# Front phase of the hybrid block reworked: RMS statistics from row-major x, the fourth SSM input tile computed before normalisation, and the S5 chain started later

A Trainium2 kernel in Tile, reviewed for correctness before it was run.

## The reference

~~~python
import jax, jax.numpy as jnp
from jax import lax
import numpy as np
D_MODEL = 1024
BATCH = 1
SEQ = 1024
DEPTH = 1
CONV_WIDTH = D_MODEL
CONV_SIZE = 31
SSM_WIDTH = D_MODEL // 2
SSM_GROUP = 16
SSM_GROUPS = SSM_WIDTH // SSM_GROUP
SSM_STATE = 64
DT_MIN = 0.001
DT_MAX = 0.1
RMS_EPS = 1e-6
LN_EPS = 1e-5
IN_SPLITS = (2 * CONV_WIDTH, CONV_WIDTH, SSM_WIDTH, SSM_WIDTH, D_MODEL, D_MODEL)
IN_WIDTH = sum(IN_SPLITS)
IN_OFFSETS = [int(v) for v in np.cumsum(IN_SPLITS)[:-1]]
kernel_name = "hybrid_conformer_conv_s5_gated_block"
def rms_norm(x, g):
    xf = x.astype(jnp.float32)
    y = xf * lax.rsqrt(jnp.mean(xf * xf, axis=-1, keepdims=True) + RMS_EPS)
    return (y * g.astype(jnp.float32)).astype(x.dtype)
def layer_norm(x, g, b):
    xf = x.astype(jnp.float32)
    mu = jnp.mean(xf, axis=-1, keepdims=True)
    xc = xf - mu
    var = jnp.mean(xc * xc, axis=-1, keepdims=True)
    y = xc * lax.rsqrt(var + LN_EPS) * g.astype(jnp.float32) + b.astype(jnp.float32)
    return y.astype(x.dtype)
def causal_depthwise_conv(u, w, b):
    c = u.shape[-1]
    y = lax.conv_general_dilated(
        u, w[:, None, :].astype(u.dtype), window_strides=(1,),
        padding=[(CONV_SIZE - 1, 0)],
        dimension_numbers=("NWC", "WIO", "NWC"),
        feature_group_count=c)
    return y + b
def s5_mimo(u, lam_re, lam_im, log_dt, b_re, b_im, c_re, c_im, d):
    bsz, length, _ = u.shape
    f32 = jnp.float32
    uf = u.astype(f32).reshape(bsz, length, SSM_GROUPS, SSM_GROUP)
    dt = jnp.exp(log_dt.astype(f32))[:, None]
    lr = lam_re.astype(f32)
    li = lam_im.astype(f32)
    mag = jnp.exp(lr * dt)
    ar = mag * jnp.cos(li * dt)
    ai = mag * jnp.sin(li * dt)
    den = lr * lr + li * li
    zr = ((ar - 1.0) * lr + ai * li) / den
    zi = (ai * lr - (ar - 1.0) * li) / den
    br = b_re.astype(f32)
    bi = b_im.astype(f32)
    bbar_re = zr[..., None] * br - zi[..., None] * bi
    bbar_im = zr[..., None] * bi + zi[..., None] * br
    bu_re = jnp.einsum("blgh,gph->blgp", uf, bbar_re)
    bu_im = jnp.einsum("blgh,gph->blgp", uf, bbar_im)
    a_re = jnp.broadcast_to(ar, bu_re.shape)
    a_im = jnp.broadcast_to(ai, bu_re.shape)
    def combine(e1, e2):
        a1r, a1i, b1r, b1i = e1
        a2r, a2i, b2r, b2i = e2
        return (a2r * a1r - a2i * a1i,
                a2r * a1i + a2i * a1r,
                a2r * b1r - a2i * b1i + b2r,
                a2r * b1i + a2i * b1r + b2i)
    _, _, s_re, s_im = lax.associative_scan(combine, (a_re, a_im, bu_re, bu_im), axis=1)
    y = (jnp.einsum("blgp,ghp->blgh", s_re, c_re.astype(f32))
         - jnp.einsum("blgp,ghp->blgh", s_im, c_im.astype(f32))
         + d.astype(f32) * uf)
    return y.reshape(bsz, length, SSM_WIDTH).astype(u.dtype)
def hybrid_layer(x, pre_g, w_in, conv_w, conv_b, conv_ln_g, conv_ln_b, w_conv_out,
                 lam_re, lam_im, log_dt, b_re, b_im, c_re, c_im, d,
                 w_glu, b_glu, w_ssm_out, w_out, post_g):
    h = rms_norm(x, pre_g)
    proj = jnp.einsum("bld,de->ble", h, w_in)
    conv_in, z_c, u_s, z_s, g_c, g_s = jnp.split(proj, IN_OFFSETS, axis=-1)
    ca, cb = jnp.split(conv_in, 2, axis=-1)
    cu = ca * jax.nn.sigmoid(cb)
    cu = causal_depthwise_conv(cu, conv_w, conv_b)
    cu = jax.nn.silu(layer_norm(cu, conv_ln_g, conv_ln_b))
    conv_out = jnp.einsum("blc,cd->bld", cu * jax.nn.silu(z_c), w_conv_out)
    y = jax.nn.gelu(s5_mimo(u_s, lam_re, lam_im, log_dt, b_re, b_im, c_re, c_im, d))
    y = y * jax.nn.sigmoid(jnp.einsum("blc,ce->ble", y, w_glu) + b_glu)
    ssm_out = jnp.einsum("blc,cd->bld", y * jax.nn.silu(z_s), w_ssm_out)
    merged = jax.nn.sigmoid(g_c) * conv_out + jax.nn.sigmoid(g_s) * ssm_out
    out = jnp.einsum("bld,de->ble", merged, w_out)
    return x + rms_norm(out, post_g)
def setup_inputs(seed: int = 0) -> dict:
    key = jax.random.key(seed)
    ks = jax.random.split(key, 24)
    f32 = jnp.float32
    nrm = lambda k, shape, scale: jax.random.normal(k, shape, f32) * scale
    L, G, P, H = DEPTH, SSM_GROUPS, SSM_STATE, SSM_GROUP
    n = jnp.arange(P, dtype=f32)
    log_dt = (jnp.log(DT_MIN) + jax.random.uniform(ks[11], (L, G), f32)
              * (jnp.log(DT_MAX) - jnp.log(DT_MIN)))
    return {
        "x": jax.random.normal(ks[0], (BATCH, SEQ, D_MODEL), f32),
        "pre_norm_gain": 1.0 + nrm(ks[1], (L, D_MODEL), 0.05),
        "w_in": nrm(ks[2], (L, D_MODEL, IN_WIDTH), D_MODEL ** -0.5),
        "conv_w": nrm(ks[3], (L, CONV_SIZE, CONV_WIDTH), CONV_SIZE ** -0.5),
        "conv_b": nrm(ks[4], (L, CONV_WIDTH), 0.02),
        "conv_ln_gain": 1.0 + nrm(ks[5], (L, CONV_WIDTH), 0.05),
        "conv_ln_bias": nrm(ks[6], (L, CONV_WIDTH), 0.02),
        "w_conv_out": nrm(ks[7], (L, CONV_WIDTH, D_MODEL), CONV_WIDTH ** -0.5),
        "ssm_lambda_re": -0.5 + nrm(ks[8], (L, G, P), 0.01),
        "ssm_lambda_im": jnp.pi * n + nrm(ks[9], (L, G, P), 0.01),
        "ssm_log_dt": log_dt,
        "ssm_b_re": nrm(ks[12], (L, G, P, H), (2.0 * H) ** -0.5),
        "ssm_b_im": nrm(ks[13], (L, G, P, H), (2.0 * H) ** -0.5),
        "ssm_c_re": nrm(ks[14], (L, G, H, P), (2.0 * P) ** -0.5),
        "ssm_c_im": nrm(ks[15], (L, G, H, P), (2.0 * P) ** -0.5),
        "ssm_d": nrm(ks[16], (L, G, H), 1.0),
        "w_ssm_glu": nrm(ks[17], (L, SSM_WIDTH, SSM_WIDTH), SSM_WIDTH ** -0.5),
        "b_ssm_glu": nrm(ks[18], (L, SSM_WIDTH), 0.02),
        "w_ssm_out": nrm(ks[19], (L, SSM_WIDTH, D_MODEL), SSM_WIDTH ** -0.5),
        "w_out": nrm(ks[20], (L, D_MODEL, D_MODEL), D_MODEL ** -0.5),
        "post_norm_gain": 1.0 + nrm(ks[21], (L, D_MODEL), 0.05),
    }
def reference(x, pre_norm_gain, w_in, conv_w, conv_b, conv_ln_gain, conv_ln_bias, w_conv_out,
              ssm_lambda_re, ssm_lambda_im, ssm_log_dt, ssm_b_re, ssm_b_im, ssm_c_re, ssm_c_im,
              ssm_d, w_ssm_glu, b_ssm_glu, w_ssm_out, w_out, post_norm_gain):
    for l in range(DEPTH):
        x = hybrid_layer(x, pre_norm_gain[l], w_in[l], conv_w[l], conv_b[l], conv_ln_gain[l],
                         conv_ln_bias[l], w_conv_out[l], ssm_lambda_re[l], ssm_lambda_im[l],
                         ssm_log_dt[l], ssm_b_re[l], ssm_b_im[l], ssm_c_re[l], ssm_c_im[l],
                         ssm_d[l], w_ssm_glu[l], b_ssm_glu[l], w_ssm_out[l], w_out[l],
                         post_norm_gain[l])
    return x
_drawn_inputs = setup_inputs
def setup_inputs(seed=0):
    import zlib
    import numpy as np
    out = dict(_drawn_inputs(seed))
    spreads = {}
    factors = {'conv_ln_bias': 4.297,
     'ssm_lambda_re': 8.0,
     'ssm_b_re': 3.612,
     'ssm_b_im': 3.635,
     'ssm_c_re': 3.617,
     'ssm_c_im': 3.573,
     'b_ssm_glu': 8.0}
    for name, (base, spread) in spreads.items():
        noise = np.random.default_rng([zlib.crc32(name.encode()), seed]).standard_normal(out[name].shape)
        drawn = base * np.exp(spread * noise) if base else spread * noise
        out[name] = __import__('jax').numpy.asarray(drawn.astype(out[name].dtype))
    for name, factor in factors.items():
        out[name] = (out[name] * factor).astype(out[name].dtype)
    return out
~~~

## The kernel before

This version passed the check below.

Parts that the change does not touch are left out, as marked.

~~~python
import math
from contextlib import ExitStack
import concourse.bass as bass
import concourse.tile as tile
from concourse import mybir
from concourse._compat import with_exitstack
F32 = mybir.dt.float32
F32R = mybir.dt.float32r
AF = mybir.ActivationFunctionType
ALU = mybir.AluOpType
RMS_EPS = 1e-6
LN_EPS = 1e-5
MAGIC = 12582912.0
E_F32 = 2.7182817459106445
E_FIX = 1.0 - math.log(E_F32)
I2PI = 1.0 / (2.0 * math.pi)
TWO_PI = 6.283185
def _round12(v):
    m, e = math.frexp(v)
    return math.ldexp(round(m * 4096.0) / 4096.0, e)
C1 = _round12(I2PI)
C2 = _round12(I2PI - C1)
C3 = I2PI - C1 - C2
M_CA, M_CB, M_ZC, M_US, M_ZS, M_GC, M_GS = 0, 8, 16, 24, 28, 32, 40
# ... lines 25 to 49 left out
):
    nc = tc.nc
    V, A, G, PE = nc.vector, nc.scalar, nc.gpsimd, nc.tensor
    const = ctx.enter_context(tc.tile_pool(name="const", bufs=1))
    small = ctx.enter_context(tc.tile_pool(name="small", bufs=3))
    xpool = ctx.enter_context(tc.tile_pool(name="xpool", bufs=2))
    tp = ctx.enter_context(tc.tile_pool(name="tp", bufs=NT))
    wp = ctx.enter_context(tc.tile_pool(name="wp", bufs=2))
    ep = ctx.enter_context(tc.tile_pool(name="ep", bufs=2))
    ps = ctx.enter_context(tc.tile_pool(name="ps", bufs=2, space=bass.MemoryType.PSUM))
    gb_scr = nc.dram_tensor("gb_scratch", (8, 128, 1024), F32, kind="Internal").ap()
    zc_scr = nc.dram_tensor("zc_scratch", (8, 128, 1024), F32, kind="Internal").ap()
    us_scr = nc.dram_tensor("us_scratch", (4, 128, 1024), F32, kind="Internal").ap()
    gc_scr = nc.dram_tensor("gc_scratch", (8, 128, 1024), F32, kind="Internal").ap()
    def T(name, dt=F32):
        return tp.tile([128, 1024], dt, tag="T", name=name)
    def PS(name, tag):
        return ps.tile([128, 1024], F32, tag=tag, name=name)
    def f32(t):
        return t.bitcast(F32)
    ident = const.tile([128, 128], F32, name="ident")
    cst = const.tile([128, 4], F32, name="cst")
    chn = const.tile([128, 3, 8], F32, name="chn")
    bgl = const.tile([128, 4], F32, name="bgl")
    cw = const.tile([128, 8, 32], F32, name="cw")
    hs = const.tile([128, 8, 16], F32, name="hs")
    nb1 = const.tile([128, 8], F32, name="nb1")
    b2 = const.tile([128, 8], F32, name="b2")
    mhalf = const.tile([128, 8], F32, name="mhalf")
    halfpi = const.tile([128, 1], F32, name="halfpi")
    iota = const.tile([128, 128], F32, name="iota")
    gcol = const.tile([128, 8], F32, name="gcol")
    lamt = const.tile([128, 3, 32], F32, name="lamt")
    sgn = cst[:, 0:1]
    nsgn = cst[:, 1:2]
    nsgn2pi = cst[:, 2:3]
    xv = x.rearrange("(n t) d -> t n d", t=8)
    ov = out.rearrange("(n t) d -> t n d", t=8)
    V.memset(mhalf, -0.5)
    V.memset(halfpi, math.pi / 2)
    ones = const.tile([128, 1], F32, name="ones")
    V.memset(ones, 1.0)
    xraw = {}
    def load_xt(k):
        xraw[k] = T(f"xt{k}")
        nc.sync.dma_start(out=xraw[k], in_=xt[k])
    wus, wusr = {}, {}
    def us_weights(k2, parts=1):
        wusr[k2] = wp.tile([128, 1024], F32, tag="wraw", name=f"wusr{k2}", bufs=WRAW)
        n = 768 // parts
        for i in range(parts):
            nc.sync.dma_start(out=wusr[k2][:, i * n:(i + 1) * n], in_=w_us[k2][:, i * n:(i + 1) * n])
    def us_split(k2, part, parts):
        if part == 0:
            wus[k2] = (wp.tile([128, 1024], F32R, tag="wh", name=f"wush{k2}", bufs=WHL),
                       wp.tile([128, 1024], F32R, tag="wl", name=f"wusl{k2}", bufs=WHL))
        h, l = wus[k2]
        n = 768 // parts
        s = slice(part * n, (part + 1) * n)
        A.activation(out=h[:, s], in_=wusr[k2][:, s], func=AF.Copy)
        V.tensor_tensor(out=l[:, s], in0=wusr[k2][:, s], in1=f32(h[:, s]), op=ALU.subtract)
        clk.fg(0.95 / parts)
    xh = xpool.tile([128, 8, 1024], F32R, tag="X", name="xh")
    xl = xpool.tile([128, 8, 1024], F32R, tag="X", name="xl")
    ssq8 = const.tile([128, 8], F32, name="ssq8")
    r8t = const.tile([128, 8], F32, name="r8t")
    def x_raw(k):
        A.activation(out=xh[:, k, :], in_=xraw[k], func=AF.Copy, scale=gcol[:, k:k + 1])
        V.scalar_tensor_tensor(out=xl[:, k, :], in0=xraw[k], scalar=gcol[:, k:k + 1], in1=f32(xh[:, k, :]),
                               op0=ALU.mult, op1=ALU.subtract)
        clk.fg(1.28)
    sqs = {}
    def x_square(k):
        sq = T(f"sq{k}")
        A.activation(out=sq, in_=xraw[k], func=AF.Square)
        if k % 4 == 0:
            sqs[k // 4] = sq
        else:
            G.tensor_tensor(out=sqs[k // 4], in0=sqs[k // 4], in1=sq, op=ALU.add)
    def x_sums(rb):
        for t in range(8):
            for i in range(2):
                PE.matmul(rb[:, t:t + 1], lhsT=sqs[i][:, t * 128:(t + 1) * 128], rhs=ones,
                          start=(i == 0), stop=(i == 1))
        V.tensor_scalar(out=ssq8, in0=rb[:, 0:8], scalar1=1.0 / 1024, scalar2=RMS_EPS, op0=ALU.mult, op1=ALU.add)
        G.tensor_tensor(out=r8t, in0=ssq8, in1=mhalf, op=ALU.pow)
    def x_spread(rb):
        for t in range(8):
            PE.matmul(rb[:, t * 128:(t + 1) * 128], lhsT=r8t[:, t:t + 1].to_broadcast([128, 128]), rhs=ident,
                      start=True, stop=True)
        rbc = T("rbc")
        A.activation(out=rbc, in_=rb, func=AF.Copy)
        return rbc
    xnorm = []
    def x_norm_low():
        k, xn = xnorm.pop()
        V.tensor_tensor(out=xl[:, k, :], in0=xn, in1=f32(xh[:, k, :]), op=ALU.subtract)
        clk.fg(1.2)
    def x_norm(k, rbc):
        xn = xraw.pop(k)
        V.scalar_tensor_tensor(out=xn, in0=xn, scalar=gcol[:, k:k + 1], in1=rbc, op0=ALU.mult, op1=ALU.mult)
        A.activation(out=xh[:, k, :], in_=xn, func=AF.Copy)
        clk.fg(1.3)
        if xnorm:
            x_norm_low()
        xnorm.append((k, xn))
    usU = {}
    def us_out(m, p, rbc=None):
        u = T(f"usT{m}")
        if rbc is None:
            A.activation(out=u, in_=p, func=AF.Copy)
        else:
            V.tensor_tensor(out=u, in0=p, in1=rbc, op=ALU.mult)
            clk.fg(1.2)
        nc.sync.dma_start(out=us_scr[m], in_=u)
        usU[m] = T(f"U{m}")
        src = us_scr[m].rearrange("(g h) (t n) -> t h g n", g=8, t=8)
        for t in range(8):
            nc.sync.dma_start(out=usU[m][16 * (7 - t):16 * (8 - t)].rearrange("p (g n) -> p g n", g=8), in_=src[t])
    def sp(name, shape=(128, 32)):
        return const.tile(list(shape), F32, name=name)
    def s5_params(P):
        cnt, scount = [0], [0]
        spar = T("spar")
        def st(name):
            scount[0] += 1
            return spar[:, scount[0] * 32 - 32:scount[0] * 32]
        def nt():
            cnt[0] += 1
            return small.tile([128, 32], F32, tag=f"sp{cnt[0] % 12}", name=f"spt{cnt[0]}", bufs=1)
        def tt(o, a, b, op):
            V.tensor_tensor(out=o, in0=a, in1=b, op=op)
            return o
        ebase2 = st("ebase")
        V.memset(ebase2, E_F32)
        def exp(o, a):
            r = nt()
            for i in range(4):
                g_ = slice(i * 8, i * 8 + 8)
                G.tensor_tensor(out=r[:, g_], in0=ebase2[:, g_], in1=a[:, g_], op=ALU.pow)
                yield 0.0, 1.6
# ... lines 191 to 194 left out
        yield 0.1, 0
        dt, mag = st("dt"), st("mag")
        yield from exp(dt, ldt)
        lrdt = tt(nt(), lr, dt, ALU.mult)
        yield from exp(mag, lrdt)
        th = tt(st("theta"), li, dt, ALU.mult)
        thh_r = const.tile([128, 32], F32R, name="thh")
        V.tensor_copy(thh_r, th)
        thh = f32(thh_r)
        thl = tt(st("thl"), th, thh, ALU.subtract)
        f = st("turnf")
        s = st("turns")
        p1 = nt()
        V.tensor_scalar(out=p1, in0=thh, scalar1=C1, scalar2=None, op0=ALU.mult)
        def rnd(o, a):
            V.tensor_scalar(out=o, in0=a, scalar1=MAGIC, scalar2=MAGIC, op0=ALU.add, op1=ALU.subtract)
# ... lines 211 to 213 left out
        q2 = nt()
        V.tensor_scalar(out=q2, in0=thl, scalar1=C1, scalar2=None, op0=ALU.mult)
        V.scalar_tensor_tensor(out=s, in0=thh, scalar=C2, in1=q2, op0=ALU.mult, op1=ALU.add)
        q3 = nt()
        V.tensor_scalar(out=q3, in0=thh, scalar1=C3, scalar2=None, op0=ALU.mult)
        q4 = nt()
        V.scalar_tensor_tensor(out=q4, in0=thl, scalar=C2, in1=q3, op0=ALU.mult, op1=ALU.add)
# ... lines 221 to 226 left out
        tt(f, f, k3, ALU.subtract)
        ph = tt(st("phi"), f, s, ALU.add)
        phh_r = const.tile([128, 32], F32R, name="phh")
        V.tensor_copy(phh_r, ph)
# ... lines 231 to 233 left out
        t8 = nt()
        V.tensor_scalar(out=t8, in0=phh, scalar1=8.0, scalar2=None, op0=ALU.mult)
        k4 = rnd(nt(), t8)
        tauh = tt(sp("tauh"), t8, k4, ALU.subtract)
        taul = sp("taul")
        V.tensor_scalar(out=taul, in0=phl, scalar1=8.0, scalar2=None, op0=ALU.mult)
        sn = st("sn")
        A.activation(out=sn, in_=ph, func=AF.Sin, scale=TWO_PI)
        ab = st("abphi")
        A.activation(out=ab, in_=ph, func=AF.Abs)
        cs = st("cs")
        A.activation(out=cs, in_=ab, func=AF.Sin, scale=-TWO_PI, bias=halfpi)
        yield 1.6, 1.5
        PR = const.tile([128, 9, 32], F32, name="PR")
        PI = const.tile([128, 9, 32], F32, name="PI")
        sPI = const.tile([128, 9, 32], F32, name="sPI")
        nPR = const.tile([128, 9, 32], F32, name="nPR")
# ... lines 251 to 254 left out
        ta = small.tile([128, 4, 32], F32, tag="pta", name="pta", bufs=1)
        tb = small.tile([128, 4, 32], F32, tag="ptb", name="ptb", bufs=1)
        def cmul(lo, n, by):
            br = PR[:, by:by + 1, :].to_broadcast([128, n, 32])
            bi = PI[:, by:by + 1, :].to_broadcast([128, n, 32])
            xr, xi = PR[:, lo:lo + n, :], PI[:, lo:lo + n, :]
            d = slice(lo + by, lo + by + n)
            a_, b_ = ta[:, 0:n, :], tb[:, 0:n, :]
            tt(a_, xr, br, ALU.mult)
            tt(b_, xi, bi, ALU.mult)
            tt(PR[:, d, :], a_, b_, ALU.subtract)
            tt(a_, xr, bi, ALU.mult)
            tt(b_, xi, br, ALU.mult)
            tt(PI[:, d, :], a_, b_, ALU.add)
        cmul(1, 1, 1)
# ... lines 270 to 273 left out
        yield 1.2, 0
        V.tensor_scalar(out=sPI, in0=PI, scalar1=sgn, scalar2=None, op0=ALU.mult)
        V.tensor_scalar(out=nPR, in0=PR, scalar1=nsgn, scalar2=None, op0=ALU.mult)
        r8 = sp("r8")
        tt(r8, mag, mag, ALU.mult)
# ... lines 279 to 281 left out
        am1 = nt()
        V.tensor_scalar(out=am1, in0=ar, scalar1=1.0, scalar2=None, op0=ALU.subtract)
        d1 = tt(nt(), lr, lr, ALU.mult)
        d2 = tt(nt(), li, li, ALU.mult)
# ... lines 286 to 290 left out
        zr = tt(nt(), n1, n2, ALU.add)
        zr = tt(st("zr"), zr, rden, ALU.mult)
        n1 = tt(nt(), ai, lr, ALU.mult)
        n2 = tt(nt(), am1, li, ALU.mult)
        zi = tt(nt(), n1, n2, ALU.subtract)
        zi = tt(nt(), zi, rden, ALU.mult)
        sz = st("sz")
        V.tensor_scalar(out=sz, in0=zi, scalar1=sgn, scalar2=None, op0=ALU.mult)
        yield 1.5, 0
        bb = T("bb").rearrange("p (r g h) -> p r g h", r=2, g=32)
# ... lines 301 to 312 left out
        tt(bsw, bsw, tmp, ALU.subtract)
        V.tensor_scalar(out=nb1, in0=chn[:, 0, :], scalar1=-1.0, scalar2=None, op0=ALU.mult)
        V.tensor_scalar(out=b2, in0=chn[:, 0, :], scalar1=2.0, scalar2=None, op0=ALU.mult)
        cwv = cw.rearrange("p c (r e) -> p c r e", e=2)
        V.tensor_tensor(out=hs, in0=cwv[:, :, :, 0], in1=cwv[:, :, :, 1], op=ALU.add)
# ... lines 318 to 320 left out
    def s5_quarter(c, P):
        g0 = c * 8
        gs = slice(g0, g0 + 8)
        def v4(t):
            return t.rearrange("p (g j h) -> p g j h", g=8, j=8)
# ... lines 326 to 333 left out
        def pe(f, cost):
            for g in range(8):
                f(g, slice(g * 128, (g + 1) * 128))
            clk.now += cost
        RT = T(f"RT{c}")
        tmp = T(f"tmp{c}")
# ... lines 340 to 344 left out
        yield 1.15, 2.5
        rp = PS(f"rp{c}", "aux")
        pe(lambda g, s: PE.transpose(rp[:, s], RT[:, s], ident), 0.9)
        R = T(f"R{c}")
        A.activation(out=R, in_=rp, func=AF.Copy)
        U = usU[c]
        O1 = T(f"O1_{c}")
# ... lines 352 to 359 left out
        O0 = small.tile([128, 8, 16], F32, tag="O0", name=f"O0_{c}", bufs=1)
# ... lines 361 to 444 left out
    def conv_gate(c, sg, pa):
        ext = ep.tile([128, 3, 7, 132], F32, tag="ext", name=f"ext{c}")
# ... lines 447 to 454 left out
    def conv_taps(c, ext):
# ... lines 456 to 464 left out
        A.activation(out=p1, in_=src(1, 0), func=AF.Identity, scale=cw[:, c, 1:2], bias=nb1[:, c:c + 1])
        A.activation(out=yo, in_=src(2, 0), func=AF.Copy, scale=hs[:, c, 0:1])
        yield 0.0, 2.2
        for r in range(1, 16):
# ... lines 469 to 478 left out
        V.scalar_tensor_tensor(out=ye[:, 0, 1:128], in0=p0[:, 0, 1:128], scalar=b2[:, c:c + 1],
                               in1=p1[:, 3, 0:127], op0=ALU.add, op1=ALU.add)
        V.tensor_scalar(out=ye[:, 0, 0:1], in0=p0[:, 0, 0:1], scalar1=chn[:, 0, c:c + 1], scalar2=None,
                        op0=ALU.add)
        V.tensor_tensor(out=yo, in0=yo, in1=p1, op=ALU.subtract)
        yield 1.1, 0
    conv_left = [8]
    def conv_chain():
        while conv_left[0]:
            if not conv_q:
                yield 0.0, 0.5
                continue
            c, e = conv_q[0]
            for v in conv_taps(c, e):
                yield v
            conv_q.pop(0)
            conv_left[0] -= 1
            clk.add(f"st{c}", ln_stat(c))
            yield 0.0, 0.0
    st8 = const.tile([128, 8, 8, 6], F32, name="st8")
    mv8 = const.tile([128, 8, 2], F32, name="mv8")
    lnr8 = const.tile([128, 2, 8], F32, name="lnr8")
    stat_left, ln_done = [8], [False]
    def ln_stat(c):
        p = PS(f"lnp{c}", "aux")
        for t in range(8):
            PE.transpose(p[:, t * 128:(t + 1) * 128], acc[c][:, t * 128:(t + 1) * 128], ident)
        clk.now += 0.9
        yield 0.0, 2.0
        for t in range(8):
# ... lines 509 to 514 left out
    def zload(c):
        zcr[c] = T(f"zcr{c}")
        nc.sync.dma_start(out=zcr[c], in_=zc_scr[c])
    def ln_chain():
        while stat_left[0]:
# ... lines 520 to 522 left out
        yield 1.6, 0.0
        V.tensor_scalar(out=lnr8[:, 1, :], in0=mv8[:, :, 1], scalar1=LN_EPS, scalar2=None, op0=ALU.add)
        G.tensor_tensor(out=lnr8[:, 0, :], in0=lnr8[:, 1, :], in1=mhalf, op=ALU.pow)
        yield 0.2, 2.0
        V.scalar_tensor_tensor(out=lnr8[:, 1, :], in0=mv8[:, :, 0], scalar=-1.0, in1=lnr8[:, 0, :],
                               op0=ALU.mult, op1=ALU.mult)
        yield 0.2, 0.5
        spread = [PS(f"ln{n}", "aux") for n in "rm"]
        for i, p in enumerate(spread):
            for t in range(8):
                PE.matmul(p[:, t * 128:(t + 1) * 128], lhsT=lnr8[:, i, t:t + 1].to_broadcast([128, 128]),
                          rhs=ident, start=True, stop=True)
        clk.now += 3.6
        zload(0)
        zload(1)
# ... lines 538 to 554 left out
    class Clock:
        def __init__(self):
            self.now = 0.0
            self.dve = 0.0
            self.tasks = []
        def fg(self, cost):
            self.dve = max(self.dve, self.now) + cost
        def run(self, i):
            t = self.tasks[i]
            try:
                cost, delay = next(t[0])
            except StopIteration:
                self.tasks.pop(i)
                return
            start = max(self.dve if cost else 0.0, t[1])
            if cost:
                self.dve = start + cost
            t[1] = start + cost + delay
        def tick(self, dt):
            self.now += dt
            while True:
                for i, t in enumerate(self.tasks):
                    if max(t[1], self.dve) <= self.now:
                        self.run(i)
                        break
                else:
                    return
        def add(self, name, gen):
            self.tasks.append([gen, self.now, name])
        def until(self, name, cond):
            while not cond():
                self.run([t[2] for t in self.tasks].index(name))
    clk = Clock()
    yh, yl, y2h, y2l = {}, {}, {}, {}
    raws, wt = {}, {}
    order = []
    def wsrc(kind, m):
        base = {"cb": M_CB, "ca": M_CA, "gc": M_GC, "gs": M_GS, "zc": M_ZC, "zs": M_ZS, "us": M_US}
        if kind in base:
            return w_in[base[kind] + m], 8
        return {"glu": (w_glu, 4), "so": (w_so, 4), "co": (w_co, 8), "wo": (w_out, 8)}[kind][0][m], \
            {"glu": 4, "so": 4, "co": 8, "wo": 8}[kind]
    rnext, wnext = [0], [0]
    def wload():
        if rnext[0] < len(order):
            u = order[rnext[0]]
            rnext[0] += 1
            src, kt = wsrc(*u)
            raw = wp.tile([128, 1024], F32, tag="wraw", name=f"wr_{u[0]}{u[1]}", bufs=WRAW)
            nc.sync.dma_start(out=raw[:, 0:kt * 128], in_=src)
            raws[u] = (raw, kt)
    def wsplit_h():
        if wnext[0] < len(order):
            u = order[wnext[0]]
            wnext[0] += 1
            raw, kt = raws.pop(u)
            n = kt * 128
            h = wp.tile([128, 1024], F32R, tag="wh", name=f"wh_{u[0]}{u[1]}", bufs=WHL)
            A.activation(out=h[:, 0:n], in_=raw[:, 0:n], func=AF.Copy)
            half[0] = (u, raw, h, n)
    def wsplit_l():
        if half[0]:
            u, raw, h, n = half[0]
            half[0] = None
            l = wp.tile([128, 1024], F32R, tag="wl", name=f"wl_{u[0]}{u[1]}", bufs=WHL)
            V.tensor_tensor(out=l[:, 0:n], in0=raw[:, 0:n], in1=f32(h[:, 0:n]), op=ALU.subtract)
            clk.fg(1.14 * n / 1024)
            wt[u] = (h, l)
            wload()
    half, posts = [None], []
    def post(f):
        posts.append(f)
    def flush():
        while posts:
            posts.pop(0)()
    def js(j):
        return slice(j * 512, (j + 1) * 512)
    def product(name, u, rh, rl, tag="mm"):
        p = PS(name, tag)
        h, l = wt.pop(u)
        kt = wsrc(*u)[1]
        for k in range(kt):
            ks = slice(k * 128, (k + 1) * 128)
            for lhs, rhs, st, sp_ in ((h, rh, k == 0, False), (h, rl, False, False), (l, rh, False, k == kt - 1)):
                for j in range(2):
                    PE.matmul(p[:, js(j)], lhsT=lhs[:, ks], rhs=rhs(k, j), start=st, stop=sp_)
            if kt == 4 and k == 0:
                wsplit_h()
            if k == (1 if kt == 8 else 0):
                flush()
            if kt == 8 and k == 2:
                wsplit_h()
            if k == (4 if kt == 8 else 2):
                wsplit_l()
            clk.tick(1.296)
        return p
    def proj(u, tag="mm"):
        return product(f"p{u[0]}{u[1]}", u, lambda k, j: xh[:, k, js(j)], lambda k, j: xl[:, k, js(j)], tag)
    pairs = [[("cb", c), ("ca", c)] for c in range(8)]
    fill = [("gc", m) for m in range(8)] + [("zc", m) for m in range(8)]
    zs, glu = [("zs", m) for m in range(4)], [("glu", m) for m in range(4)]
    gso = [[("gs", m), ("so", m)] for m in range(8)]
    gc, zc = fill[0:8], fill[8:16]
    seq = [("us", 3)] + pairs[0] + gc[0:1] + pairs[1] + gc[1:8] + pairs[2] + zc[0:2] + pairs[3] + zc[2:4]
    seq += [("yhl", 0)] + glu + zs[0:1] + pairs[4] + zs[1:4] + [("y2", 0)] + pairs[5] + gso[0] + gso[1] + pairs[6]
    seq += gso[2] + gso[3] + pairs[7] + zc[4:6] + gso[4] + zc[6:8] + gso[5] + gso[6] + gso[7][0:1] + [("cu", 0)]
    seq += gso[7][1:2]
    seq += [("co", m) for m in range(8)]
    NOW = ("yhl", "y2", "cu")
    order += [u for u in seq if u[0] not in NOW] + [("wo", k) for k in range(WHL)]
    load_xt(0)
    nc.sync.dma_start(out=gcol, in_=pre_g)
    us_weights(0, 2)
    load_xt(1)
    load_xt(2)
    us_weights(1)
    load_xt(3)
    nc.sync.dma_start(out=lamt, in_=lam)
    nc.sync.dma_start(out=cst, in_=cst_in)
    nc.sync.dma_start(out=ident, in_=ident_in)
    load_xt(4)
    load_xt(5)
    P5 = {}
    P5_ready, s5_done = [False], [False]
    def s5_chain():
        yield from s5_params(P5)
        for c in range(4):
            while not P5_ready[0]:
                yield 0.0, 0.5
            yield from s5_quarter(c, P5)
        for c in range(4):
            yh[c], yl[c] = T(f"yh{c}", F32R), T(f"yl{c}", F32R)
            A.activation(out=yh[c], in_=y32[c], func=AF.Copy)
            V.tensor_tensor(out=yl[c], in0=y32[c], in1=f32(yh[c]), op=ALU.subtract)
            yield 1.15, 0
        s5_done[0] = True
        yield 0.0, 0.0
    bmt = T("bmt").rearrange("p (r g h) -> p r g h", r=2, g=32)
    cmt = T("cmt").rearrange("p (r g h) -> p r g h", r=2, g=32)
    dmt = T("dmt")[0:16, 0:512].rearrange("p (g h) -> p g h", g=32)
    clk.now = clk.dve = 0.0
    usp = {m: PS(f"usp{m}", "aux" if m == 2 else "mm") for m in range(3)}
    for k in range(2):
        x_raw(k)
        us_split(0, k, 2)
    rb = PS("rb", "aux")
    rbc = None
    for k in range(8):
        if k == 0:
            us_weights(2)
            load_xt(6)
            load_xt(7)
        if k == 1:
            nc.sync.dma_start(out=bmt, in_=bmat)
            us_weights(3)
        if k == 2:
            for d_, s_ in ((chn, chan), (cw, conv_w), (iota, iota_in), (bgl, bglu), (cmt, cmat), (dmt, dmat)):
                nc.sync.dma_start(out=d_, in_=s_)
        if k + 2 < 8:
            x_raw(k + 2)
            if k % 2 == 0:
                us_split(k // 2 + 1, 0, 1)
        for k_ in {0: (0, 1, 2), 1: (3,), 2: (4, 5), 3: (6, 7)}.get(k, ()):
            x_square(k_)
        if k == 5:
            for _ in range(WRAW):
                wload()
        h, l = wus[k // 2]
        c0 = (k % 2) * 384
        kk = [slice(c0 + m * 128, c0 + m * 128 + 128) for m in range(3)]
        passes = ((h, xh), (l, xh), (h, xl))
        for n_, (m, i) in enumerate([(m, i) for i in range(3) for m in range(3)]):
            lhs, rhs = passes[i]
            for j in range(2):
                js_ = slice(j * 512, (j + 1) * 512)
                PE.matmul(usp[m][:, js_], lhsT=lhs[:, kk[m]], rhs=rhs[:, k, js_], start=(k == 0 and i == 0),
                          stop=(k == 7 and i == 2))
            if n_ == 4:
                if k == 4:
                    x_sums(rb)
                if k == 5:
                    rbc = x_spread(rb)
                    clk.dve = max(clk.dve, clk.now + 1.5)
                    clk.add('s5', s5_chain())
                for k_ in {6: (0, 1), 7: (2, 3)}.get(k, ()):
                    x_norm(k_, rbc)
                if k == 7:
                    wsplit_h()
                    wsplit_l()
            clk.tick(0.45)
    for k in range(4, 8):
        x_norm(k, rbc)
    us_out(0, usp[0], rbc)
    x_norm_low()
    us_out(1, usp[1], rbc)
    us_out(2, usp[2], rbc)
    P5_ready[0] = True
    clk.add('conv', conv_chain())
    mgh, mgl = {}, {}
    hold, sgs, gbk = {}, {}, {}
    def split(dst_h, dst_l, src):
        A.activation(out=dst_h, in_=src, func=AF.Copy)
        V.tensor_tensor(out=dst_l, in0=src, in1=f32(dst_h), op=ALU.subtract)
        clk.fg(1.15)
    def mul_y(m, t):
        V.tensor_tensor(out=y32[m], in0=y32[m], in1=t, op=ALU.mult)
        clk.fg(1.15)
    def report(s_):
        if VERBOSE:
            print(f"{clk.now:8.1f} dve {clk.dve:8.1f} {s_} conv_left {conv_left[0]} pending {len(conv_q)} s5 {s5_done[0]} ln {ln_done[0]}")
    for u in seq:
        kind, m = u
        report(u)
        if kind == "cb":
            p = proj(u)
            def f(p=p, m=m):
                sg = T(f"sg{m}")
                A.activation(out=sg, in_=p, func=AF.Sigmoid)
                hold["sg"] = sg
        elif kind == "ca":
            p = proj(u)
            def f(p=p, m=m):
                if len(conv_q) == 2:
                    n = conv_left[0]
                    clk.until('conv', lambda: conv_left[0] < n)
                conv_q.append((m, conv_gate(m, hold.pop("sg"), p)))
        elif kind in ("gc", "zc"):
            p = proj(u)
            def f(p=p, m=m, kind=kind):
                t = T(f"{kind}t{m}")
                A.activation(out=t, in_=p, func=AF.Sigmoid if kind == "gc" else AF.Silu)
                nc.sync.dma_start(out=(gc_scr if kind == "gc" else zc_scr)[m], in_=t)
        elif kind == "us":
            p = proj(u, "aux")
            def f(p=p, m=m):
                us_out(m, p)
        elif kind == "yhl":
            clk.until('s5', lambda: s5_done[0])
            continue
        elif kind == "glu":
            p = product(f"pgl{m}", u, lambda k, j: yh[k][:, js(j)], lambda k, j: yl[k][:, js(j)])
            def f(p=p, m=m):
                t = T(f"glt{m}")
                A.activation(out=t, in_=p, func=AF.Sigmoid, bias=bgl[:, m:m + 1])
                post(lambda: mul_y(m, t))
        elif kind == "zs":
            p = proj(u)
            def f(p=p, m=m):
                t = T(f"zst{m}")
                A.activation(out=t, in_=p, func=AF.Silu)
                V.tensor_tensor(out=y32[m], in0=y32[m], in1=t, op=ALU.mult)
                clk.fg(1.15)
                y2h[m], y2l[m] = T(f"y2h{m}", F32R), T(f"y2l{m}", F32R)
                split(y2h[m], y2l[m], y32[m])
        elif kind == "y2":
            clk.add('ln', ln_chain())
            continue
        elif kind == "gs":
            p = proj(u)
            def f(p=p, m=m):
                sgs[m] = T(f"gst{m}")
                A.activation(out=sgs[m], in_=p, func=AF.Sigmoid)
        elif kind == "so":
            p = product(f"pso{m}", u, lambda k, j: y2h[k][:, js(j)], lambda k, j: y2l[k][:, js(j)])
            def f(p=p, m=m):
                t = sgs.pop(m)
                V.tensor_tensor(out=t, in0=p, in1=t, op=ALU.mult)
                clk.fg(1.15)
                nc.sync.dma_start(out=gb_scr[m], in_=t)
        elif kind == "cu":
            flush()
            clk.until('conv', lambda: not conv_left[0])
            for c in range(8):
                if any(t_[2] == f"st{c}" for t_ in clk.tasks):
                    clk.until(f"st{c}", lambda c=c: not any(t_[2] == f"st{c}" for t_ in clk.tasks))
            clk.until('ln', lambda: ln_done[0])
            cuh = xpool.tile([128, 8, 1024], F32R, tag="X", name="cuh")
            cul = xpool.tile([128, 8, 1024], F32R, tag="X", name="cul")
            cu_left = [8]
            def cu_chain():
                for c in range(8):
                    A.activation(out=cuh[:, c, :], in_=acc[c], func=AF.Copy)
                    V.tensor_tensor(out=cul[:, c, :], in0=acc[c], in1=f32(cuh[:, c, :]), op=ALU.subtract)
                    cu_left[0] -= 1
                    yield 1.15, 0.0
            clk.add('cu', cu_chain())
            continue
        elif kind == "co":
            clk.until('cu', lambda: not cu_left[0])
            sgt = T(f"sgr{m}")
            nc.sync.dma_start(out=sgt, in_=gc_scr[m])
            gbt = T(f"gbr{m}")
            nc.sync.dma_start(out=gbt, in_=gb_scr[m])
            p = product(f"pco{m}", u, lambda k, j: cuh[:, k, js(j)], lambda k, j: cul[:, k, js(j)])
            def f(p=p, m=m, sgt=sgt, gbt=gbt):
                V.tensor_tensor(out=sgt, in0=p, in1=sgt, op=ALU.mult)
# ... lines 851 to 856 left out
    xw = [xpool.tile([128, 8, 1024], F32R, tag="X", name=f"wox{i}") for i in range(2)]
    for k in range(8):
        if k < WHL:
            if ("wo", k) not in wt:
                wsplit_h()
                wsplit_l()
            woh[k], wol[k] = wt[("wo", k)]
        else:
            raw = wp.tile([128, 1024], F32, tag="wraw", name=f"wor{k}", bufs=WRAW)
            nc.sync.dma_start(out=raw, in_=w_out[k])
            woh[k], wol[k] = xw[0][:, k, :], xw[1][:, k, :]
            split(woh[k], wol[k], raw)
    pog = T("postg")
    nc.sync.dma_start(out=pog, in_=post_g.partition_broadcast(128))
    def out_k(p, t, k, jj=(0, 1)):
        s = slice(t * 128, (t + 1) * 128)
        for lhs, rhs, st, sp_ in ((mgh, woh, k == 0, False), (mgh, wol, False, False), (mgl, woh, False, k == 7)):
            for j in jj:
                PE.matmul(p[:, js(j)], lhsT=lhs[k][:, s], rhs=rhs[k][:, js(j)], start=st, stop=sp_)
    def out_load(t):
        xo[t] = T(f"xo{t}")
        nc.sync.dma_start(out=xo[t], in_=xv[t])
    xo = {}
    def out_tail(pj, t):
# ... lines 881 to 883 left out
        ssq = small.tile([128, 2], F32, tag="ossq", name=f"ossq{t}")
        for i, p in enumerate(pj):
            s = slice(i * n, (i + 1) * n)
            A.activation(out=q[:, s], in_=p, func=AF.Square, accum_out=ssq[:, i:i + 1])
            V.tensor_tensor(out=o[:, s], in0=p, in1=pog[:, s], op=ALU.mult)
        v = small.tile([128, 1], F32, tag="ov", name=f"ov{t}")
        if len(pj) > 1:
            V.tensor_tensor(out=v, in0=ssq[:, 0:1], in1=ssq[:, 1:2], op=ALU.add)
        V.tensor_scalar(out=v, in0=v if len(pj) > 1 else ssq[:, 0:1], scalar1=1.0 / 1024, scalar2=RMS_EPS,
                        op0=ALU.mult, op1=ALU.add)
        r = small.tile([128, 1], F32, tag="rstd", name=f"orstd{t}")
        G.tensor_tensor(out=r, in0=v, in1=mhalf[:, 0:1], op=ALU.pow)
        xt = xo.pop(t)
        for i in range(len(pj)):
            s = slice(i * n, (i + 1) * n)
            V.scalar_tensor_tensor(out=o[:, s], in0=o[:, s], scalar=r, in1=xt[:, s], op0=ALU.mult, op1=ALU.add)
            nc.sync.dma_start(out=ov[t][:, s], in_=o[:, s])
    pt = [PS(f"po{t}", "aux" if t < 2 else "mm") for t in range(4)]
    for k in range(8):
        for t in range(4):
# ... lines 904 to 910 left out
    for t in range(4, 7):
        p = PS(f"po{t}", "aux" if t < 6 else "mm")
        for k in range(8):
            out_k(p, t, k)
        out_load(t + 1)
        out_tail([p], t)
    pl = [PS(f"po7{j}", "mm" if j else "aux") for j in range(2)]
    for j in range(2):
        for k in range(8):
            out_k(pl[j], 7, k, (j,))
    out_tail([pl[j][:, js(j)] for j in range(2)], 7)
VERBOSE = False
NT = 21
WRAW = 2
WHL = 2
_INS = ["x", "xt", "w_us", "w_in", "w_co", "w_glu", "w_so", "w_out", "pre_g", "post_g", "conv_w", "chan",
        "bglu", "lam", "bmat", "cmat", "dmat", "ident", "cst", "iota"]
def _layout(inp):
# ... lines 929 to 951 left out
    lr, li = inp["ssm_lambda_re"][0].T, inp["ssm_lambda_im"][0].T
    ldt = np.broadcast_to(inp["ssm_log_dt"][0][None, :], (64, 32))
    d["lam"] = np.stack([np.concatenate([a, a], 0) for a in (ldt, lr, li)], 1)
    br, bi = inp["ssm_b_re"][0].transpose(1, 0, 2), inp["ssm_b_im"][0].transpose(1, 0, 2)
# ... lines 956 to 968 left out
    d["iota"] = np.tile(np.arange(128, dtype=f)[None, :], (128, 1))
    return d
def kernel(**inputs):
    import numpy as np
    import concourse.bacc as _bacc
    from concourse.bass_utils import run_bass_kernel_spmd as _run
    nc = _bacc.Bacc("TRN2", target_bir_lowering=False, num_devices=1)
    data = _layout({k: np.asarray(v) for k, v in inputs.items()})
    arrays, args = {}, []
    for name in _INS:
        a = np.ascontiguousarray(data[name])
        arrays[f"in_{name}_dram"] = a
        args.append(nc.dram_tensor(f"in_{name}_dram", a.shape, mybir.dt.from_np(a.dtype), kind="ExternalInput").ap())
    o = nc.dram_tensor("out_0_dram", (1024, 1024), F32, kind="ExternalOutput").ap()
# ... lines 983 to 987 left out
~~~

## The change

The row sums of squares now come from loading x in token-major form and using the ScalarE Square with its accumulator output. This replaces squaring the transposed tiles, adding them on GpSimd and summing with ones-matmuls. The fourth u_s tile joins the other three: it is multiplied from the un-normalised x split and scaled by the broadcast 1/rms when it leaves PSUM. While that product runs, the x tiles are normalised in place behind it, one k-block at a time. The S5 work is queued only after all four u_s tiles are out.

~~~diff
--- before.py
+++ after.py
@@ -86,10 +86,8 @@
     xv = x.rearrange("(n t) d -> t n d", t=8)
     ov = out.rearrange("(n t) d -> t n d", t=8)
     V.memset(mhalf, -0.5)
     V.memset(halfpi, math.pi / 2)
-    ones = const.tile([128, 1], F32, name="ones")
-    V.memset(ones, 1.0)
     xraw = {}
     def load_xt(k):
         xraw[k] = T(f"xt{k}")
         nc.sync.dma_start(out=xraw[k], in_=xt[k])
@@ -117,22 +115,14 @@
         A.activation(out=xh[:, k, :], in_=xraw[k], func=AF.Copy, scale=gcol[:, k:k + 1])
         V.scalar_tensor_tensor(out=xl[:, k, :], in0=xraw[k], scalar=gcol[:, k:k + 1], in1=f32(xh[:, k, :]),
                                op0=ALU.mult, op1=ALU.subtract)
         clk.fg(1.28)
-    sqs = {}
-    def x_square(k):
-        sq = T(f"sq{k}")
-        A.activation(out=sq, in_=xraw[k], func=AF.Square)
-        if k % 4 == 0:
-            sqs[k // 4] = sq
-        else:
-            G.tensor_tensor(out=sqs[k // 4], in0=sqs[k // 4], in1=sq, op=ALU.add)
-    def x_sums(rb):
-        for t in range(8):
-            for i in range(2):
-                PE.matmul(rb[:, t:t + 1], lhsT=sqs[i][:, t * 128:(t + 1) * 128], rhs=ones,
-                          start=(i == 0), stop=(i == 1))
-        V.tensor_scalar(out=ssq8, in0=rb[:, 0:8], scalar1=1.0 / 1024, scalar2=RMS_EPS, op0=ALU.mult, op1=ALU.add)
+    def x_square(t):
+        xi = T(f"xin{t}")
+        nc.sync.dma_start(out=xi, in_=xv[t])
+        A.activation(out=xi, in_=xi, func=AF.Square, accum_out=ssq8[:, t:t + 1])
+    def x_rms():
+        V.tensor_scalar(out=ssq8, in0=ssq8, scalar1=1.0 / 1024, scalar2=RMS_EPS, op0=ALU.mult, op1=ALU.add)
         G.tensor_tensor(out=r8t, in0=ssq8, in1=mhalf, op=ALU.pow)
     def x_spread(rb):
         for t in range(8):
             PE.matmul(rb[:, t * 128:(t + 1) * 128], lhsT=r8t[:, t:t + 1].to_broadcast([128, 128]), rhs=ident,
@@ -153,15 +143,12 @@
         if xnorm:
             x_norm_low()
         xnorm.append((k, xn))
     usU = {}
-    def us_out(m, p, rbc=None):
+    def us_out(m, p, rbc):
         u = T(f"usT{m}")
-        if rbc is None:
-            A.activation(out=u, in_=p, func=AF.Copy)
-        else:
-            V.tensor_tensor(out=u, in0=p, in1=rbc, op=ALU.mult)
-            clk.fg(1.2)
+        V.tensor_tensor(out=u, in0=p, in1=rbc, op=ALU.mult)
+        clk.fg(1.2)
         nc.sync.dma_start(out=us_scr[m], in_=u)
         usU[m] = T(f"U{m}")
         src = us_scr[m].rearrange("(g h) (t n) -> t h g n", g=8, t=8)
         for t in range(8):
@@ -654,15 +641,15 @@
     fill = [("gc", m) for m in range(8)] + [("zc", m) for m in range(8)]
     zs, glu = [("zs", m) for m in range(4)], [("glu", m) for m in range(4)]
     gso = [[("gs", m), ("so", m)] for m in range(8)]
     gc, zc = fill[0:8], fill[8:16]
-    seq = [("us", 3)] + pairs[0] + gc[0:1] + pairs[1] + gc[1:8] + pairs[2] + zc[0:2] + pairs[3] + zc[2:4]
+    seq = pairs[0] + gc[0:1] + pairs[1] + gc[1:8] + pairs[2] + zc[0:2] + pairs[3] + zc[2:4]
     seq += [("yhl", 0)] + glu + zs[0:1] + pairs[4] + zs[1:4] + [("y2", 0)] + pairs[5] + gso[0] + gso[1] + pairs[6]
     seq += gso[2] + gso[3] + pairs[7] + zc[4:6] + gso[4] + zc[6:8] + gso[5] + gso[6] + gso[7][0:1] + [("cu", 0)]
     seq += gso[7][1:2]
     seq += [("co", m) for m in range(8)]
     NOW = ("yhl", "y2", "cu")
-    order += [u for u in seq if u[0] not in NOW] + [("wo", k) for k in range(WHL)]
+    order += [("us", 3)] + [u for u in seq if u[0] not in NOW] + [("wo", k) for k in range(WHL)]
     load_xt(0)
     nc.sync.dma_start(out=gcol, in_=pre_g)
     us_weights(0, 2)
     load_xt(1)
@@ -696,9 +683,8 @@
     usp = {m: PS(f"usp{m}", "aux" if m == 2 else "mm") for m in range(3)}
     for k in range(2):
         x_raw(k)
         us_split(0, k, 2)
-    rb = PS("rb", "aux")
     rbc = None
     for k in range(8):
         if k == 0:
             us_weights(2)
@@ -713,10 +699,13 @@
         if k + 2 < 8:
             x_raw(k + 2)
             if k % 2 == 0:
                 us_split(k // 2 + 1, 0, 1)
-        for k_ in {0: (0, 1, 2), 1: (3,), 2: (4, 5), 3: (6, 7)}.get(k, ()):
-            x_square(k_)
+        if 1 <= k <= 4:
+            x_square(2 * k - 2)
+            x_square(2 * k - 1)
+        if k == 5:
+            x_rms()
         if k == 5:
             for _ in range(WRAW):
                 wload()
         h, l = wus[k // 2]
@@ -729,26 +718,32 @@
                 js_ = slice(j * 512, (j + 1) * 512)
                 PE.matmul(usp[m][:, js_], lhsT=lhs[:, kk[m]], rhs=rhs[:, k, js_], start=(k == 0 and i == 0),
                           stop=(k == 7 and i == 2))
             if n_ == 4:
-                if k == 4:
-                    x_sums(rb)
-                if k == 5:
-                    rbc = x_spread(rb)
-                    clk.dve = max(clk.dve, clk.now + 1.5)
-                    clk.add('s5', s5_chain())
-                for k_ in {6: (0, 1), 7: (2, 3)}.get(k, ()):
-                    x_norm(k_, rbc)
-                if k == 7:
+                if k == 6:
+                    rbc = x_spread(PS("rb", "aux"))
                     wsplit_h()
                     wsplit_l()
+                    clk.dve = max(clk.dve, clk.now + 1.5)
             clk.tick(0.45)
-    for k in range(4, 8):
+    us_out(0, usp[0], rbc)
+    us_out(1, usp[1], rbc)
+    h, l = wt.pop(("us", 3))
+    usp[3] = PS("usp3", "aux")
+    for k in range(8):
+        ks = slice(k * 128, (k + 1) * 128)
+        for lhs, rhs, st, sp_ in ((h, xh, k == 0, False), (h, xl, False, False), (l, xh, False, k == 7)):
+            for j in range(2):
+                PE.matmul(usp[3][:, js(j)], lhsT=lhs[:, ks], rhs=rhs[:, k, js(j)], start=st, stop=sp_)
         x_norm(k, rbc)
-    us_out(0, usp[0], rbc)
+        if k == 2:
+            wsplit_h()
+            wsplit_l()
+        clk.tick(1.296)
     x_norm_low()
-    us_out(1, usp[1], rbc)
     us_out(2, usp[2], rbc)
+    us_out(3, usp[3], rbc)
+    clk.add('s5', s5_chain())
     P5_ready[0] = True
     clk.add('conv', conv_chain())
     mgh, mgl = {}, {}
     hold, sgs, gbk = {}, {}, {}
@@ -783,12 +778,8 @@
             def f(p=p, m=m, kind=kind):
                 t = T(f"{kind}t{m}")
                 A.activation(out=t, in_=p, func=AF.Sigmoid if kind == "gc" else AF.Silu)
                 nc.sync.dma_start(out=(gc_scr if kind == "gc" else zc_scr)[m], in_=t)
-        elif kind == "us":
-            p = proj(u, "aux")
-            def f(p=p, m=m):
-                us_out(m, p)
         elif kind == "yhl":
             clk.until('s5', lambda: s5_done[0])
             continue
         elif kind == "glu":
~~~

## The check

The check is the build for the chip, then a run in the instruction-level simulator with its race detector on. The run must end, and the outputs must be finite and agree with the reference within bounds. The ways it can end:

A. it passes
B. a data race: two accesses to the same memory (SBUF, PSUM or DRAM) that nothing orders, a PSUM bank conflict among them
C. a semaphore race: a wait that different increments can meet, or an increment or clear that is not ordered with a wait and can change what the wait sees
D. deadlock or hang: instructions wait on each other for ever, whether the build finds the cycle, the simulator stops, or the run times out
E. NaN or inf turns up in an output or on the way
F. wrong values: finite, but they differ from the reference by more than the check allows
G. a read of memory that was never written or still holds another tile's data, or an access out of bounds
H. the build refuses the kernel: no space, an operand or instruction that the hardware rules do not allow, or a check of the builder such as low-precision accumulation
I. the chip stops the program with an error

## The review, before the run

**PSUM slots (tags `aux` and `mm`, two slots of two banks each).** `usp0` and `usp1` fill `mm`, and `usp2` takes one `aux` slot. `PS("rb", "aux")` at k=6 takes the second. `usp[3] = PS("usp3", "aux")` is a third `aux` tile. It can have rb's slot once `A.activation(out=rbc, in_=rb, ...)` is done, and that copy does not depend on usp3. No cycle. `usp2` stays until `us_out(2, ...)`, which needs rbc and T slots. Each group has one `start` per bank: `k == 0` with `(h, xh)`, for both j halves. The eight `start=True` spread matmuls write rb's own banks, so the Trainium skill's PSUM page on written-bits raises no conflict.

**xh/xl overwritten while usp3 reads them.** `x_norm(k, rbc)` rewrites `xh[:, k, :]` after the six matmuls of block k in program order. `x_norm_low` rewrites `xl[:, k-1, :]` one trip later. Tile sees both as write-after-read. Later blocks still read raw data, so usp3 is wholly un-normalised and `us_out(3, usp[3], rbc)` scales it once. The final `x_norm_low()` finishes xl block 7.

**Statistics layout.** `xv[t]` puts token 8n+t on partition n. Column t·128+n of the transposed x is the same token, as the output stage confirms by pairing `xv[t]` with columns `t*128`. So `ssq8[:, t:t+1]` holds what the old matmul wrote. k=1..4 covers t=0..7, so `x_rms` reads no unwritten column. The gain is not in the sum, as before. `accum_out` is used the same way in `out_tail`. The in-place Square has identical input and output addresses.

**Weight slots (two each of wraw, wh, wl).** `order` still begins with `("us", 3)`. At k=5 two loads reuse the slots of `wusr2` and `wusr3`, both already split. At k=6 the us3 split takes the slots of `wus[2]`, last read at k=5. At k==2 of the new loop the cb0 split takes those of `wus[3]`, last read at k=7. `wt.pop(("us", 3))` finds its entry, and `("cb", 0)` is ready for the first product. One split per product is kept.

**T slots (21).** Eight xt, bmt, cmt, dmt and eight xin make 19 even if no xin were released; rbc makes 20. With the xin tiles gone, the base is 12. Four `us_out` calls add at most eight, giving 20 before any xt is counted as freed. The front phase cannot block.

**Later S5 start.** This is the place that deserves the least trust. `clk.add('s5', ...)` moves from about 22 to about 43 on the model clock, so S5 code interleaves differently with the conv chain. If more `acc` tiles are live during the last quarters, T could run short. Three things limit that:
- U tiles die as y32 tiles appear.
- Only four conv pairs precede `yhl`, where `clk.until('s5', ...)` forces completion.
- The `len(conv_q) == 2` rule already forces conv 0 and 1 during S5.

The s5 parameter phase now sees four U tiles instead of eight xt tiles, which is lighter. The omitted quarter code prevents an exact count. A real deadlock would also need releases that depend on the blocked tile, not mere pressure.

**aux sharing.** S5 and `ln_stat` share `aux` in a new order, but the visible `ln_stat` tile has its own readers and should drain without another `aux` tile.

**Names and calls.** Every `us_out` call passes rbc. References to the outer variable `rb`, to `sqs` and to the `us` branch are gone from visible code. `ones` could only matter in an omitted line.

**DRAM.** us_scr keeps its write-then-read pattern; x is only read.

**Numerics.** fp32 accumulation on ScalarE, and usp3 has the same three-pass split product as usp0–2.

Chances: A 84, B 2, C 1, D 6, E 1, F 2, G 1, H 3, I 0.

Forecast: A.

## The result

The version read memory that it had not written, or went out of bounds.

~~~text
RuntimeError: Attempt to read data for sbuf tensor nb1_84 (id: 12) accessed memory that's uninitialized
~~~

## The repair

A later version passed the same check. Against the failing version:

~~~diff
--- before.py
+++ after.py
@@ -292,23 +292,18 @@
         szb = sz.unsqueeze(2).to_broadcast([128, 32, 16])
         tt(bbar, bmt[:, 0], zrb, ALU.mult)
         tt(tmp, bmt[:, 1], szb, ALU.mult)
         tt(bbar, bbar, tmp, ALU.add)
         yield 1.8, 0
         tt(bsw, bmt[:, 1], zrb, ALU.mult)
         tt(tmp, bmt[:, 0], szb, ALU.mult)
         yield 1.8, 0
         tt(bsw, bsw, tmp, ALU.subtract)
-        V.tensor_scalar(out=nb1, in0=chn[:, 0, :], scalar1=-1.0, scalar2=None, op0=ALU.mult)
-        V.tensor_scalar(out=b2, in0=chn[:, 0, :], scalar1=2.0, scalar2=None, op0=ALU.mult)
-        cwv = cw.rearrange("p c (r e) -> p c r e", e=2)
-        V.tensor_tensor(out=hs, in0=cwv[:, :, :, 0], in1=cwv[:, :, :, 1], op=ALU.add)
-        yield 1.0, 0
         P.update(PR=PR, PI=PI, sPI=sPI, nPR=nPR, r8=r8, bbar=bbar, bsw=bsw, tauh=tauh, taul=taul)
     y32 = {}
     def s5_quarter(c, P):
         g0 = c * 8
         gs = slice(g0, g0 + 8)
         def v4(t):
             return t.rearrange("p (g j h) -> p g j h", g=8, j=8)
         def v3(t):
             return t.rearrange("p (g n) -> p g n", g=8)
@@ -699,18 +694,25 @@
         if k + 2 < 8:
             x_raw(k + 2)
             if k % 2 == 0:
                 us_split(k // 2 + 1, 0, 1)
         if 1 <= k <= 4:
             x_square(2 * k - 2)
             x_square(2 * k - 1)
         if k == 5:
             x_rms()
+        if k == 3:
+            V.tensor_scalar(out=nb1, in0=chn[:, 0, :], scalar1=-1.0, scalar2=None, op0=ALU.mult)
+            V.tensor_scalar(out=b2, in0=chn[:, 0, :], scalar1=2.0, scalar2=None, op0=ALU.mult)
+            cwv = cw.rearrange("p c (r e) -> p c r e", e=2)
+            V.tensor_tensor(out=hs, in0=cwv[:, :, :, 0], in1=cwv[:, :, :, 1], op=ALU.add)
+            clk.fg(0.6)
+            clk.add('s5', s5_chain())
         if k == 5:
             for _ in range(WRAW):
                 wload()
         h, l = wus[k // 2]
         c0 = (k % 2) * 384
         kk = [slice(c0 + m * 128, c0 + m * 128 + 128) for m in range(3)]
         passes = ((h, xh), (l, xh), (h, xl))
         for n_, (m, i) in enumerate([(m, i) for i in range(3) for m in range(3)]):
             lhs, rhs = passes[i]
@@ -736,19 +738,18 @@
                 PE.matmul(usp[3][:, js(j)], lhsT=lhs[:, ks], rhs=rhs[:, k, js(j)], start=st, stop=sp_)
         x_norm(k, rbc)
         if k == 2:
             wsplit_h()
             wsplit_l()
         clk.tick(1.296)
     x_norm_low()
     us_out(2, usp[2], rbc)
     us_out(3, usp[3], rbc)
-    clk.add('s5', s5_chain())
     P5_ready[0] = True
     clk.add('conv', conv_chain())
     mgh, mgl = {}, {}
     hold, sgs, gbk = {}, {}, {}
     def split(dst_h, dst_l, src):
         A.activation(out=dst_h, in_=src, func=AF.Copy)
         V.tensor_tensor(out=dst_l, in0=src, in1=f32(dst_h), op=ALU.subtract)
         clk.fg(1.15)
     def mul_y(m, t):
~~~

## Which parts matter

Each of these was run through the same check:

- only the part of the repair at lines 301 to 305 (from `V.tensor_scalar(out=nb1, in0=chn[:, 0, :], scalar1=-1.0, scalar2=None,`) of the failing version: was refused by the build ("  line 969, in kernel: with tile.TileContext(nc) as tc, tc.manual_schedule():")
- only the part of the repair at lines 708 to 708 (from `if k == 5:`) of the failing version: deadlocked ("DeadlockException: Deadlock detected! / Tile Mt1_2417 (needed by I-2418, InstMemset from kernel.py::379) is waiting for a slot of tag 'T' of pool 'tp' (bufs=21); all of that tag's slots are held by E21_2138, E23_2409, Et1_2136, Et3_2407, O1_1_2088, O1_3_2367, U1_464, U2_555, U3_567, acc0_836, bb_1265, cmt_122, dmt_123, kr1_2414, ta1_2141, ta3_2412, tb1_2160, tk1_2387, y32_0_1978, y32_1_1764, y32_2_2171. / If the tiles on a line above must be live at the same time, raise bufs= for their tag or give some of them another tag.")
- only the part of the repair at lines 745 to 745 (from `clk.add('s5', s5_chain())`) of the failing version: was refused by the build ("ValueError: 's5' is not in list /   line 974, in kernel: tile_hybrid_block(tc, *args, o) /   line 782, in tile_hybrid_block: clk.until('s5', lambda: s5_done[0])")
- the repair without its part at lines 301 to 305 (from `V.tensor_scalar(out=nb1, in0=chn[:, 0, :], scalar1=-1.0, scalar2=None,`) of the failing version: passed the check
- the repair without its part at lines 708 to 708 (from `if k == 5:`) of the failing version: was refused by the build ("ValueError: 's5' is not in list /   line 969, in kernel: tile_hybrid_block(tc, *args, o) /   line 777, in tile_hybrid_block: clk.until('s5', lambda: s5_done[0])")
- the repair without its part at lines 745 to 745 (from `clk.add('s5', s5_chain())`) of the failing version: deadlocked ("DeadlockException: Deadlock detected! / Tile O0_1_1426 (needed by I-1427, InstTensorScalarPtr from kernel.py::343) is waiting for a slot of tag 'O0' of pool 'small' (bufs=1); all of that tag's slots are held by O0_0_1409. / If the tiles on a line above must be live at the same time, raise bufs= for their tag or give some of them another tag.")

## Why

**The fault.** `nb1`, `b2` and `hs` are written in one place only, near the end of `s5_params`, after its last arithmetic on `bsw`. They are read in `conv_taps`, first by `A.activation(out=p1, in_=src(1, 0), func=AF.Identity, scale=cw[:, c, 1:2], bias=nb1[:, c:c + 1])`, then by `scale=hs[:, c, 0:1]` and `scalar=b2[:, c:c + 1]`. Both pieces of code are generators that `Clock` interleaves while the kernel is traced. No printed line makes the conv chain wait for the parameters; only the modelled clock kept them apart. A read traced before its write has no earlier write to depend on, so no wait is made and the simulator sees unwritten bytes. `nb1` is read one line before `hs`, which fits the name in the message.

**The arithmetic.** Before the change the chain was added at k=5, n_=4, at 5 × 4.05 + 4 × 0.45 = 22.05. The first `ca` product ended no earlier than 32.4 + 10.37 + 20.74 = 63.5.

After the change it is added at 32.4 + 8 × 1.296 = 42.8, and the first `ca` product ends at 63.5. The yields ahead of the `nb1` write, two of which (`yield 1.8, 0`) only the repair diff prints, sum to 0.1 + 6.4 + 6.4 + 3.1 + 1.2 + 1.5 + 1.8 + 1.8 = 22.3, already more than the 20.7 available.

There is also a backlog, since `tick` runs a task only when `max(t[1], self.dve) <= self.now`. From 32.4 the foreground charges are four `us_out` (4.8), eight `x_norm` (10.4), eight `x_norm_low` (9.6) and one split (1.14). They put `clk.dve` at 58.3 or more when the chain is added. The `yield 0.1, 0` therefore starts no earlier than 58.3, and the `nb1` write is traced no earlier than 80.6. The conv chain polls every 0.5 and has channel tile 0 queued from about 63.5. Omitted yields and the cost of `conv_gate` shift these figures, but the gap is about 17.

**The repair.** The k == 3 block writes the three tiles in straight-line code, after the k == 2 DMAs of `chn` and `cw`, and starts S5 there. The removal at line 745 takes away the late start. These two hunks belong together:
- The k == 3 block alone, without the removal at 745, leaves two `s5` chains. It deadlocked on tag `T`.
- The repair without the removal at 745 also has two chains. There `O0_0` carries the lower number (1409), and the later `O0_1` (1426) waits for the only `O0` slot, which `O0_0` holds.
- With the late start removed and none added, the build stops with `'s5' is not in list`.

The removal at lines 301 to 305 is not needed: the repair without it passed, the same values then being written twice. That removal alone was refused. It leaves the three tiles with no writer, though the printed message gives only a stack line.

This is a cure. The writes now precede every read in traced order, whatever the clock says, so real dependencies are recorded.

**Not settled.** The k == 3 hunk does two things, and no run separates them. Hoisting only the three writes and leaving the S5 start late should remove this message (not run); whether the rest of that version then passes is unknown. Starting S5 at k == 3 with the writes left in `s5_params` might also pass (not run), but would again rest on the modelled clock alone.

## On a chip

Yes: ScalarE would use whatever bytes lay in `nb1` as the convolution bias, and so would in general give wrong values, finite or not depending on those bytes, for at least the first channel tile. This rests on the code, where the read is traced before the write and nothing orders the read after the write; it was not run on a chip.

## The review in hindsight

The review picked the right place, "Later S5 start", and had the clock figures "from about 22 to about 43". The step that went wrong was to treat the new interleaving as a matter of slots only: "If more `acc` tiles are live during the last quarters, T could run short." It did not check whether the two chains share data.

`V.tensor_scalar(out=nb1, ...)` in `s5_params` and `bias=nb1[:, c:c + 1]` in `conv_taps` were both in plain view. It also counted "the `len(conv_q) == 2` rule already forces conv 0 and 1 during S5" as reassurance, though conv work running before the S5 parameters are written is the danger. The yields printed at that point sum to 18.7, under the 20.7 between the new start and the first `ca`. Adding the foreground backlog, which holds the chain back to 58.3 or later, puts the write at 77.0 or later and would have shown the read overtaking the write.

Its view that slots would not deadlock held: the failing version built and reached the simulator. The x-statistics and `usp3` checks stand, as the repair leaves that code alone.

## What to carry to other kernels

When traced code is interleaved by a cost model or by generators, moving a task's start can change program order, and dependency tracking makes a read wait only for writes traced before it. For each moved task, list every tile it writes that another task reads, and look for an explicit gate or straight-line write. If only modelled time separates the two, add up the costs and the backlog to see whether the order holds now, and prefer to hoist the shared constants as the k == 3 block does, since the sum says nothing about the next change. When moving a start, remove the old one: two copies of the chain deadlocked here over slots.
